# A change to a kernel

A Trainium2 kernel in Tile for eight cores. Each change is traced through the code before it is run; then its result is given, and at the end why.

## The inputs

From the reference program:

~~~python
D_MODEL = 1024
BATCH = 1
SEQ = 256
DEPTH = 2
D_FF = 2816
CONV_K = 4
SSM_EXPAND = 2
SSM_INNER = SSM_EXPAND * D_MODEL
SSM_HEAD_DIM = 64
SSM_HEADS = SSM_INNER // SSM_HEAD_DIM
SSM_GROUPS = 4
SSM_STATE = 128
SSM_CONV_DIM = SSM_INNER + 2 * SSM_GROUPS * SSM_STATE
SSM_CHUNK = 128
DN_HEADS = 8
DN_HEAD_K = 128
DN_HEAD_V = 128
DN_K_DIM = DN_HEADS * DN_HEAD_K
DN_V_DIM = DN_HEADS * DN_HEAD_V
DN_CONV_DIM = 2 * DN_K_DIM + DN_V_DIM
DN_CHUNK = 64
IN_SPLIT_SIZES = (SSM_INNER, SSM_CONV_DIM, SSM_HEADS,
                  DN_CONV_DIM, DN_V_DIM, DN_HEADS, DN_HEADS,
                  D_MODEL, D_MODEL)
IN_DIM = sum(IN_SPLIT_SIZES)
EPS = 1e-6
kernel_name = "hybrid_ssd_gdn_macaron_trunk"
_drawn_inputs = setup_float32
def setup_float32(seed: int = 0) -> dict:
    key = jax.random.key(0)
    k = jax.random.split(key, 23)
    f32 = jnp.float32
    def dense(kk, shape, fan_in):
        return jax.random.normal(kk, shape, f32) * fan_in ** -0.5
    def gain(kk, shape):
        return 1.0 + 0.02 * jax.random.normal(kk, shape, f32)
    def dt_bias(kk, shape):
        u = jax.random.uniform(kk, shape, f32)
        dt = jnp.exp(u * (math.log(0.1) - math.log(1e-3)) + math.log(1e-3))
        return dt + jnp.log(-jnp.expm1(-dt))
    def a_log(kk, shape):
        return jnp.log(jax.random.uniform(kk, shape, f32, 1.0, 16.0))
    L = DEPTH
    return {
        "x": jax.random.normal(k[0], (BATCH, SEQ, D_MODEL), f32),
        "ffn1_norm": gain(k[1], (L, D_MODEL)),
        "ffn1_w_in": dense(k[2], (L, D_MODEL, 2 * D_FF), D_MODEL),
        "ffn1_w_out": dense(k[3], (L, D_FF, D_MODEL), D_FF),
        "mix_norm": gain(k[4], (L, D_MODEL)),
        "w_in": dense(k[5], (L, D_MODEL, IN_DIM), D_MODEL),
        "ssm_conv_w": dense(k[6], (L, CONV_K, SSM_CONV_DIM), CONV_K),
        "ssm_conv_b": 0.02 * jax.random.normal(k[7], (L, SSM_CONV_DIM), f32),
        "ssm_dt_bias": dt_bias(k[8], (L, SSM_HEADS)),
        "ssm_a_log": a_log(k[9], (L, SSM_HEADS)),
        "ssm_d": 1.0 + 0.1 * jax.random.normal(k[10], (L, SSM_HEADS), f32),
        "ssm_norm": gain(k[11], (L, SSM_INNER)),
        "ssm_w_branch": dense(k[12], (L, SSM_INNER, D_MODEL), SSM_INNER),
        "dn_conv_w": dense(k[13], (L, CONV_K, DN_CONV_DIM), CONV_K),
        "dn_dt_bias": dt_bias(k[14], (L, DN_HEADS)),
        "dn_a_log": a_log(k[15], (L, DN_HEADS)),
        "dn_norm": gain(k[16], (L, DN_HEAD_V)),
        "dn_w_branch": dense(k[17], (L, DN_V_DIM, D_MODEL), DN_V_DIM),
        "w_out": dense(k[18], (L, D_MODEL, D_MODEL), D_MODEL),
        "ffn2_norm": gain(k[19], (L, D_MODEL)),
        "ffn2_w_in": dense(k[20], (L, D_MODEL, 2 * D_FF), D_MODEL),
        "ffn2_w_out": dense(k[21], (L, D_FF, D_MODEL), D_FF),
        "final_norm": gain(k[22], (D_MODEL,)),
    }
def setup_float32(seed=0):
    import zlib
    import numpy as np
    out = dict(_drawn_inputs(seed))
    spreads = {}
    factors = {'ffn1_norm': 3.879,
     'ssm_conv_b': 2.948,
     'ssm_norm': 17.561,
     'dn_norm': 29.208,
     'ffn2_norm': 5.748,
     'final_norm': 7.957}
    for name, (base, spread) in spreads.items():
        noise = np.random.default_rng([zlib.crc32(name.encode()), seed]).standard_normal(out[name].shape)
        drawn = base * np.exp(spread * noise) if base else spread * noise
        out[name] = __import__('jax').numpy.asarray(drawn.astype(out[name].dtype))
    for name, factor in factors.items():
        out[name] = (out[name] * factor).astype(out[name].dtype)
    return out
def setup_inputs():
    return {k: jnp.asarray(v).astype(jnp.bfloat16) for k, v in setup_float32(0).items()}
~~~

## The kernel

This version passes the check below. Parts that the changes do not touch are left out, as marked.

~~~python
import numpy as np
import ml_dtypes
from concourse import mybir
import concourse.bass as bass
AF = mybir.ActivationFunctionType
ALU = mybir.AluOpType
AX = mybir.AxisListType
BF = mybir.dt.bfloat16
F32 = mybir.dt.float32
C8 = ("core_a", "core_b", "hbm")
GROUPS = [list(range(8))]
L = 2
EPS = 1e-6
def input_shard_spec():
    return {
        "ffn1_w_out": (None, C8, None),
        "ffn2_w_out": (None, C8, None),
        "ssm_dt_bias": (None, C8),
        "ssm_a_log": (None, C8),
        "ssm_d": (None, C8),
        "dn_dt_bias": (None, C8),
        "dn_a_log": (None, C8),
# ... lines 23 to 48 left out
ENG = mybir.EngineType
TICK = 8192 / 2.4
class Ham:
    def __init__(self):
        self.tick, self.cols, self.streak = 0, 0, 0
    def add(self, t, cols):
        k = int((t + 8700) / TICK)
        while self.tick < k:
            self.streak = self.streak + 1 if self.cols >= 3060 else 0
            self.cols = 0
            self.tick += 1
        self.cols += cols
        cyc = (1 / 1.2, 1 / 2.4, 1 / 1.95)[min(self.streak, 2)]
        return max(25, cols * cyc)
HOP = {"PE": 180, "DVE": 90, "ACT": 90, "POOL": 100, "SP": 0}
class Op:
    __slots__ = ("eng", "cost", "lat", "dma", "fn", "deps", "order", "tail", "bias", "nd", "succ", "ready", "start", "end", "key", "load", "gate", "inst", "send", "slack", "cols", "warm", "bank")
class Rec:
    def __init__(self, tc):
        self.tc, self.nc = tc, tc.nc
        self.ops, self.w, self.r, self.touch, self.tags = [], {}, {}, {}, {}
        self.bias = 0
        self.last_sp = None
        self.streams = {}
    def alloc(self, tag, bufs, tile):
        self.tags.setdefault((tag, bufs), []).append(tile.name)
        return tile
    @staticmethod
    def span(ap):
        n = ap.tensor.name
        if n.startswith("bank"):
            return n, 0, 1 << 30
        pairs = list(ap.ap)
        ps = pairs[0][0]
        lo = ap.offset % ps if ps else 0
        return n, lo, lo + 1 + sum((c - 1) * st for st, c in pairs[1:])
    def add(self, eng, cost, reads, writes, fn, lat=0, dma=None, after=()):
        op = Op()
        op.eng, op.cost, op.fn, op.lat, op.dma, op.bias = eng, cost, fn, lat, dma, self.bias
        op.deps, op.order = set(after), set()
        op.load, op.gate, op.inst, op.send, op.cols, op.warm = False, None, None, False, 0, 0
        i = len(self.ops)
        for ap in reads:
            n, lo, hi = self.span(ap)
            op.deps.update(j for a, b, j in self.w.get(n, ()) if a < hi and lo < b)
        for ap in writes:
            n, lo, hi = self.span(ap)
            op.deps.update(j for a, b, j in self.w.get(n, ()) if a < hi and lo < b)
            op.deps.update(j for a, b, j in self.r.get(n, ()) if a < hi and lo < b)
        for ap in reads:
            n, lo, hi = self.span(ap)
            self.r.setdefault(n, []).append((lo, hi, i))
            self.touch.setdefault(n, []).append(i)
        for ap in writes:
            n, lo, hi = self.span(ap)
            if not n.startswith("bank"):
                self.w[n] = [t for t in self.w.get(n, ()) if not (lo <= t[0] and t[1] <= hi)]
                self.r[n] = [t for t in self.r.get(n, ()) if not (lo <= t[0] and t[1] <= hi)]
            self.w.setdefault(n, []).append((lo, hi, i))
            self.touch.setdefault(n, []).append(i)
        op.deps.discard(i)
        if eng == "SP":
            if self.last_sp is not None:
                op.order.add(self.last_sp)
            self.last_sp = i
        self.ops.append(op)
        return i
    def place(self):
        ops = self.ops
        for (tag, bufs), names in self.tags.items():
            names = [n for n in names if n in self.touch]
            for k, n in enumerate(names):
# ... lines 121 to 226 left out
    def issue(self, placed):
        ops = self.ops
        with self.tc.manual_schedule(engines={ENG.PE, ENG.DVE, ENG.Activation, ENG.Pool, ENG.SP}):
            for i in placed:
# ... lines 231 to 236 left out
                if ops[i].gate is not None:
                    self.tc.add_manual_dep(ops[i].inst, ops[ops[i].gate].inst.name, mybir.DependencyInfo(
                        mybir.DependencyClass.Sync, mybir.DependencyReason.DATA), reason="behind the send")
class RecEng:
    WR = ("out", "accum_out")
    def __init__(self, rec, eng, real):
        self.rec, self.eng, self.real = rec, eng, real
# ... lines 244 to 254 left out
            psum = any(v.tensor.name.startswith("bank") for v in aps.values())
# ... lines 256 to 273 left out
    def __init__(self, rec):
        nc = rec.nc
        self.vector = RecEng(rec, "DVE", nc.vector)
        self.scalar = RecEng(rec, "ACT", nc.scalar)
        self.gpsimd = RecEng(rec, "POOL", nc.gpsimd)
        self.inline_tensor = nc.inline_tensor
        self.real = nc
class Bank:
    def __init__(self, K, tile, tag, f32):
        self.K, self.tile, self.first = K, tile, True
        self.tag, self.f32, self.used = tag, f32, 0
    def __getitem__(self, key):
        return self.tile[key]
    def mm(self, out, lhsT, rhs, stop=False):
        K = self.K
        start, self.first = self.first, False
        n = out.free_size()
        cost = max(25, 0.56 * n) * (4 if rhs.dtype == F32 else 1)
        i = K.rec.add("PE", cost, [lhsT, rhs], [out], lambda: K.rnc.tensor.matmul(
            out, lhsT=lhsT, rhs=rhs, start=start, stop=stop, skip_group_check=True))
        K.rec.ops[i].cols = n * (4 if rhs.dtype == F32 else 1)
        K.rec.ops[i].bank = self
        self.used = max(self.used, out.offset % 512 + n)
    def tr(self, out, in_, ident):
        self.first = False
        i = self.K.rec.add("PE", 70, [in_, ident], [out], lambda: self.K.rnc.tensor.transpose(out, in_, ident))
        self.K.rec.ops[i].cols = 128
        self.K.rec.ops[i].bank = self
class Kern:
    STOP = None
    DOUBLE = {"PQ", "YX", "Wn", "macc", "rstd1", "sqd", "h0", "h1", "ss0", "ss1"}
    def __init__(self, tc, ins, outs, wp, cp, ap, ap1, pp, pd):
        self.rec = Rec(tc)
        self.rnc, rnc = tc.nc, RecNC(self.rec)
        self.hf = 0
        self.pd = pd
        self.tc, self.nc, self.ins, self.out = tc, rnc, ins, outs[0]
        self.wp, self.cp, self.ap, self.ap1, self.pp = wp, cp, ap, ap1, pp
    def bank(self, shape=(128, 512), dt=F32, kind="P"):
        pool = self.pp if kind == "P" else self.pd
        tag = f"{kind}{self.hf}"
        return Bank(self, self.rec.alloc(tag, 2, pool.tile(list(shape), dt, name="bank", tag=tag)), tag, dt == F32)
    def warm(self):
        for b in self.rec.live.values():
            if b.f32 and b.used <= 384:
                self.rnc.tensor.matmul(b.tile[:, 384:512], lhsT=self.onesb[:], rhs=self.onesb[:], start=False, stop=False, skip_group_check=True)
                return
    def t(self, shape, dt, name):
        pool = self.ap if name in self.DOUBLE else self.ap1
        tag = f"{name}_{self.hf}"
        return self.rec.alloc(tag, 2 if pool is self.ap else 1, pool.tile(list(shape), dt, name=name, tag=tag))
    @property
    def hf(self):
        return self._hf
    @hf.setter
    def hf(self, v):
        self._hf = v
        self.rec.bias = 2500 * (1 - v)
    def dma(self, out, in_, dur=None, eng="SP"):
        if dur is None:
            nb = in_.free_size() * in_.shape[0] * (4 if in_.dtype == F32 else 2)
            run = 1
            for st, c in reversed(list(in_.ap)):
                if st != run:
                    break
                run *= c
            run *= 4 if in_.dtype == F32 else 2
            dur = max(10, nb / 335.0 * max(1.0, 512.0 / run) if run >= 64 else nb / run * 0.45)
        sb = [v for v in (in_,) if self.is_sb(v)], [v for v in (out,) if self.is_sb(v)]
        q = self.rnc.sync if eng == "SP" else self.rnc.gpsimd
        return self.rec.add(eng, 380 if eng == "SP" else 500, sb[0], sb[1], lambda: q.dma_start(out=out, in_=in_), lat=900, dma=dur)
    def is_sb(self, ap):
        return ap.tensor.name not in self.ext
    def load_x(self):
        nc, ins, cp = self.nc, self.ins, self.cp
        self.x = cp.tile([128, 2, 1024], BF, name="x")
        self.nrm0 = cp.tile([8, 128], BF, name="nrm0")
        self.ncol0 = cp.tile([128, 8], F32, name="ncol0")
        self.xo = cp.tile([128, 2, 128], BF, name="xo")
        self.cb = cp.tile([128, 8, 128], BF, name="cb")
# ... lines 354 to 359 left out
        def later(i):
            if i == 2:
                self.dma(out=self.x[:, 1, :], in_=ins["x"][0, 128:256, :])
            if i == 6:
                self.dma(out=self.xo[:], in_=ins["x"][0].rearrange("(a p) f -> p a f", p=128)[:, :, bass.ds(pid * 128, 128)])
                self.dma(out=self.cb[:, 1:8, :].rearrange("p a b -> p (a b)"), in_=tcb[:, 128:1024])
        self.load_ffn(0, "ffn1", later)
        self.epsc = cp.tile([128, 1], F32, name="epsc")
        nc.vector.memset(self.epsc[:], EPS)
        self.onesb = cp.tile([128, 128], BF, name="onesb")
        nc.vector.memset(self.onesb[:], 1.0)
        self.one_f = cp.tile([128, 1], F32, name="one_f")
        nc.vector.memset(self.one_f[:], 1.0)
        self.ident = self.cb[:, 0, :]
# ... lines 374 to 380 left out
    def alloc_weights(self):
# ... lines 382 to 384 left out
        for n in ("ffn1", "ffn2"):
            f[n + "g"] = wp.tile([128, 8, 384], BF, name=f"{n}g")
            f[n + "u"] = wp.tile([128, 8, 384], BF, name=f"{n}u")
            f[n + "o"] = wp.tile([128, 3, 1024], BF, name=f"{n}o")
# ... lines 389 to 393 left out
        w["bs"] = wp.tile([128, 16, 128], BF, name="wbs")
        w["bd"] = wp.tile([128, 8, 128], BF, name="wbd")
        w["o"] = wp.tile([128, 8, 128], BF, name="wo")
        self.rec.bias = 0
        for l in range(L):
            w = dict(f)
            w["c"] = [wp.tile([128, 8, 256], BF, name=f"wx{l}")] + [
                wp.tile([128, 8, 128], BF, name=f"w{s}{l}") for s in ("B", "C", "q", "k", "v", "zd", "gd")]
            w["zg"] = wp.tile([128, 8, 384], BF, name=f"wzg{l}")
            w["sm"] = wp.tile([128, 8, 6], BF, name=f"wsm{l}")
            self.W.append(w)
    def wdma(self, out, in_):
        op = self.rec.ops[self.dma(out=out, in_=in_)]
        op.load, op.slack = True, self.slack
        if self.behind is not None:
            op.order.add(self.behind)
    def load_ffn(self, l, f, hook=lambda i: None):
        nc, ins, w, pid = self.nc, self.ins, self.W[l], self.pid
# ... lines 412 to 423 left out
    def load_mix(self, l):
        nc, ins, w, pid = self.nc, self.ins, self.W[l], self.pid
        src = ins["w_in"][l].rearrange("(k p) f -> p k f", p=128)
        grp = self.grp
        def ld(dst, off, n):
            step = 8 if l or n < 128 else 4
            for k in range(0, 8, step):
                self.wdma(dst[:, k:k + step, :], src[:, k:k + step, bass.ds(off, n)])
# ... lines 432 to 436 left out
    def load_mix1(self, l):
        src, w, pid, grp = self.ins["w_in"][l].rearrange("(k p) f -> p k f", p=128), self.W[l], self.pid, self.grp
        def ld(dst, off, n):
            step = 8 if l or n < 128 else 4
            for k in range(0, 8, step):
                self.wdma(dst[:, k:k + step, :], src[:, k:k + step, bass.ds(off, n)])
# ... lines 443 to 449 left out
    def load_mix2(self, l):
        nc, ins, w = self.nc, self.ins, self.W[l]
        self.wdma(w["bs"][:].rearrange("p (c t) f -> p c t f", t=2), ins["ssm_w_branch"][l].rearrange("(c p t) f -> p c t f", p=128, t=2))
        self.wdma(w["bd"][:], ins["dn_w_branch"][l].rearrange("(k p) f -> p k f", p=128))
        self.wdma(w["o"][:], ins["w_out"][l].rearrange("(k p) f -> p k f", p=128))
    def load_params(self):
        nc, ins, cp, pid, grp = self.nc, self.ins, self.cp, self.pid_a, self.grp_a
        self.rows = rows = cp.tile([56, 128], BF, name="prows")
        self.norm = norm = cp.tile([16, 128], BF, name="pnorm")
        nc.vector.memset(norm[:], 0.0)
        self.nrow = nrow = cp.tile([2, 256], BF, name="nrow")
        self.brow = cp.tile([128, L, 512], BF, name="brow")
        nc.vector.memset(self.brow[:], 0.0)
        self.srow = srow = cp.tile([1, L, 16], BF, name="srow")
        nc.vector.memset(srow[:], 0.0)
        def q(out, in_):
            self.dma(out=out, in_=in_, eng="POOL", dur=12)
        q(norm[0:2, :], ins["mix_norm"][:, :])
        q(norm[2:4, :], ins["ffn2_norm"][:, :])
        q(norm[4:6, :], ins["ffn1_norm"][:, bass.ds(pid * 128, 128)])
        q(norm[6:8, :], ins["dn_norm"][:, :])
        q(norm[12:13, :], ins["final_norm"][:].unsqueeze(0))
        cw = ins["ssm_conv_w"].rearrange("l k c -> (l k) c")
        dw = ins["dn_conv_w"].rearrange("l k c -> (l k) c")
        q(rows[0:16, :], cw[:, bass.ds(pid * 256, 256)].rearrange("r (t c) -> t r c", t=2))
        q(rows[16:32, :], cw[:, 2048:3072].rearrange("r (t c) -> t r c", t=2)[:, :, bass.ds(grp * 128, 128)])
        q(rows[32:56, :], dw.rearrange("r (t c) -> t r c", t=3)[:, :, bass.ds(pid * 128, 128)])
        q(nrow[:, :], ins["ssm_norm"][:, :])
        q(srow[:, :, 0:4], ins["ssm_dt_bias"][:, :].unsqueeze(0))
        q(srow[:, :, 4:5], ins["dn_dt_bias"][:, :].unsqueeze(0))
        q(srow[:, :, 6:10], ins["ssm_a_log"][:, :].unsqueeze(0))
        q(srow[:, :, 10:11], ins["dn_a_log"][:, :].unsqueeze(0))
        q(srow[:, :, 11:15], ins["ssm_d"][:, :].unsqueeze(0))
        cbias = ins["ssm_conv_b"][:, :].unsqueeze(0)
        q(self.brow[0:1, :, 0:256], cbias[:, :, bass.ds(pid * 256, 256)])
        q(self.brow[0:1, :, 256:384], cbias[:, :, bass.ds(grp * 128 + 2048, 128)])
        q(self.brow[0:1, :, 384:512], cbias[:, :, bass.ds(grp * 128 + 2560, 128)])
    def prep_norms(self):
        nc, cp = self.nc, self.cp
        self.onesc = cp.tile([128, 1], BF, name="onesc")
        nc.vector.memset(self.onesc[:], 1.0)
        self.hf = 1
        b = self.bank((128, 1024), BF, kind="D")
        b.tr(b[:, 0:16], self.norm[:], self.ident[0:16, 0:16])
        self.pcol = cp.tile([128, 16], F32, name="pcol")
        nc.vector.tensor_copy(out=self.pcol[:], in_=b[:, 0:16])
    def prep_params(self):
        nc, cp, rows, nrow, srow = self.nc, self.cp, self.rows, self.nrow, self.srow
        self.hf = 1
        self.onesr = cp.tile([1, 128], BF, name="onesr")
        nc.vector.memset(self.onesr[:], 1.0)
        b = self.bank((128, 1024), BF, kind="D")
        b.tr(b[:, 0:56], rows[:], self.ident[0:56, 0:56])
        for t in range(2):
            b.tr(b[:, 56 + 2 * t:58 + 2 * t], nrow[:, t::2], self.ident[0:2, 0:2])
        self.pcb = cp.tile([128, 56], BF, name="pcb")
        nc.vector.tensor_copy(out=self.pcb[:], in_=b[:, 0:56])
        self.nsc = cp.tile([128, 4], F32, name="nsc")
        nc.vector.tensor_copy(out=self.nsc[:], in_=b[:, 56:60])
        b = self.bank(kind="D")
        b.mm(b[:, 0:32], self.onesr[:], srow[:].rearrange("p a b -> p (a b)"), stop=True)
        self.sb = cp.tile([128, L, 16], F32, name="sbc")
        nc.vector.tensor_copy(out=self.sb[:].rearrange("p a b -> p (a b)"), in_=b[:, 0:32])
        self.nega = cp.tile([128, L, 5], F32, name="nega")
        nc.scalar.activation(out=self.nega[:], in_=self.sb[:, :, 6:11], func=AF.Exp)
        nc.vector.tensor_scalar(out=self.nega[:], in0=self.nega[:], scalar1=-1.0, scalar2=None, op0=ALU.mult)
        self.diag, self.dI = {}, {}
    def make_diag(self, l):
        nc, cp = self.nc, self.cp
        if True:
            if l == 0:
                self.diag_t = cp.tile([128, 7, 4, 128], BF, name="diag"), cp.tile([128, 4, 128], BF, name="dI")
            d, e = self.diag_t
            for t in (4, 5, 6, 0, 1, 2, 3):
                eng = nc.vector if t > 3 and not l else nc.gpsimd
                c = 8 * t + 4 * l
                eng.tensor_mul(out=d[:, t, :, :], in0=self.ident.unsqueeze(1).broadcast_to([128, 4, 128]),
                                     in1=self.pcb[:, c:c + 4].unsqueeze(2).broadcast_to([128, 4, 128]))
            nc.gpsimd.tensor_mul(out=e[:], in0=self.ident.unsqueeze(1).broadcast_to([128, 4, 128]),
                                 in1=self.sb[:, l, 11:15].unsqueeze(2).broadcast_to([128, 4, 128]))
            self.diag[l] = d
            self.dI[l] = e
    def xbuf(self, shape, name, hf):
        key = f"{name}{hf}"
        if key not in self.bufs:
            self.bufs[key] = self.cp.tile(list(shape), BF, name=f"x_{key}")
        return self.bufs[key]
    def exchange(self, hf, dst, src, st, **kw):
        slot = self.slots
        self.slots += 1
        def go():
            cc = self.cc
            inc = cc.remote_dma_broadcast_einops(dst, src, remote_sem=cc.sems[slot], **kw)
            return cc.wait_inc(cc.sems[slot], inc, acquire=[dst])
        nb = dst.free_size() * 128 * 2
        i = self.rec.add("POOL", 130, [src], [dst], go, lat=300, dma=nb / 360.0)
        self.rec.ops[i].send = True
        self.sent = i
    def gather(self, hf, dst, src, st="s"):
        self.exchange(hf, dst, src, st, repeat="R p f -> S p R f")
    def alltoall(self, hf, dst, src):
        self.exchange(hf, dst, src, "s", rearrange="R p S f -> S p R f")
    def rstd(self, ss, n, cnt=1):
        nc = self.nc
        lg = self.t([128, cnt], F32, f"lg{cnt}")
        nc.scalar.activation(out=lg[:], in_=ss, func=AF.Ln, scale=1.0 / n, bias=self.epsc[:])
        r = self.t([128, cnt], F32, f"rstd{cnt}")
        nc.scalar.activation(out=r[:], in_=lg[:], func=AF.Exp, scale=-0.5)
        return r
    def inv1p(self, e):
        n = e.shape[-1] if len(e.shape) == 2 else e.shape[1] * e.shape[2]
        f = self.t([128, 512], F32, "lnf")
        v = f[:, 0:n] if len(e.shape) == 2 else f[:, 0:n].rearrange("p (a b) -> p a b", a=e.shape[1])
        self.nc.scalar.activation(out=v, in_=e, func=AF.Ln, bias=self.one_f[:])
        self.nc.scalar.activation(out=e, in_=v, func=AF.Exp, scale=-1.0)
    def hilo(self, x, n, name):
        nc = self.nc
        p = self.t([128, 2, n], BF, name)
        nc.vector.tensor_copy(out=p[:, 0, :], in_=x[:])
        nc.vector.tensor_sub(out=p[:, 1, :], in0=x[:], in1=p[:, 0, :])
        return p
    def rowbc(self, r, hf):
        self.hf = hf
        b = self.bank(kind="D")
        p = self.hilo(r, 1, "rhl")
        for i in range(2):
            b.mm(b[:, 0:128], p[:, i, 0:1].broadcast_to([128, 128]), self.ident, stop=(i == 1))
        R = self.t([128, 128], F32, f"R{hf}")
        self.nc.scalar.activation(out=R[:], in_=b[:, 0:128], func=AF.Copy)
        return R
    def stage0(self, hf):
        self.hf = hf
        nc = self.nc
        sq = self.t([128, 1024], BF, "lnf")
        ss = self.t([128, 1], F32, f"ss0{hf}")
# ... lines 585 to 590 left out
        hT = self.xbuf([128, 8, 130], "hT", hf)
        for q in range(2):
            b = self.bank((128, 1024), BF)
            for k in range(4):
                b.tr(b[:, k * 128:(k + 1) * 128], self.x[:, hf, (4 * q + k) * 128:(4 * q + k + 1) * 128], self.ident)
            nc.vector.tensor_mul(out=hT[:, 4 * q:4 * q + 4, 0:128], in0=b[:, 0:512].rearrange("p (k t) -> p k t", k=4),
                                 in1=self.ncol0[:, 4 * q:4 * q + 4].unsqueeze(2).broadcast_to([128, 4, 128]))
        R = self.rowbc(r, hf)
        b = self.bank((128, 1024), BF, kind="D")
        b.tr(b[:, 0:128], self.xo[:, hf, :], self.ident)
        h = self.t([128, 128], F32, f"h{hf}")
        nc.vector.tensor_copy(out=h[:], in_=b[:, 0:128])
        return dict(hT=hT, r=r, R=R, h=h)
    def hsend(self, hf, h, col, final=False):
        self.hf = hf
        nc = self.nc
        pay = self.t([128, 130], BF, f"pay{hf}")
        w = self.pcol[:, col:col + 1]
        if final:
            hw = self.t([128, 128], BF, "hwf")
            nc.vector.tensor_scalar(out=hw[:], in0=h[:], scalar1=w, scalar2=None, op0=ALU.mult)
            b = self.bank((128, 1024), BF)
            b.tr(b[:, 0:128], hw[:], self.ident)
            nc.vector.tensor_copy(out=pay[:, 0:128], in_=b[:, 0:128])
        else:
            nc.vector.tensor_scalar(out=pay[:, 0:128], in0=h[:], scalar1=w, scalar2=None, op0=ALU.mult)
        sq = self.t([128, 128], BF, f"hsq{hf}")
        nc.scalar.activation(out=sq[:], in_=h[:], func=AF.Square)
        b = self.bank()
        b.mm(b[:, 0:1], sq[:], self.onesc[:], stop=True)
        nc.vector.tensor_copy(out=pay[:, 128:129], in_=b[:, 0:1])
        nc.vector.tensor_sub(out=pay[:, 129:130], in0=b[:, 0:1], in1=pay[:, 128:129])
        hT = self.xbuf([128, 8, 130], "hT", hf)
        self.gather(hf, hT[:], pay[:])
        ss = self.t([128, 1], F32, f"ss{hf}")
        nc.vector.tensor_reduce(out=ss[:], in_=hT[:, :, 128:130], axis=AX.XY, op=ALU.add)
        r = self.rstd(ss[:], 1024)
        d = dict(hT=hT, r=r, h=h)
        if not final:
            d["R"] = self.rowbc(r, hf)
        return d
    def ffn(self, l, f, hf, st):
        self.hf = hf
        nc, w = self.nc, self.W[l]
        hT, R, Rb = st["hT"], st["R"], st["R"]
        g, u = self.bank(), self.bank()
        for b, wt in ((g, w[f + "g"]), (u, w[f + "u"])):
            for m in range(3):
                for k in range(8):
                    b.mm(b[:, m * 128:(m + 1) * 128], wt[:, k, m * 128:(m + 1) * 128], hT[:, k, 0:128], stop=(m == 2 and k == 7))
        v3 = lambda b: b[:, 0:384].rearrange("p (m t) -> p m t", m=3)
        G = self.t([128, 3, 128], BF, "fG")
        nc.vector.tensor_mul(out=G[:], in0=v3(g), in1=R[:].unsqueeze(1).broadcast_to([128, 3, 128]))
        Gc = self.t([128, 3, 128], BF, "fC")
        nc.vector.tensor_scalar(out=Gc[:], in0=G[:], scalar1=-80.0, scalar2=None, op0=ALU.max)
        E = self.t([128, 3, 128], BF, "fE")
        nc.scalar.activation(out=E[:], in_=Gc[:], func=AF.Exp, scale=-1.0)
        GR = self.t([128, 3, 128], BF, "fS")
        nc.vector.tensor_mul(out=GR[:], in0=G[:], in1=Rb[:].unsqueeze(1).broadcast_to([128, 3, 128]))
        P = self.t([128, 3, 128], BF, "fP")
        nc.vector.tensor_mul(out=P[:], in0=v3(u), in1=GR[:])
        H = self.t([128, 3, 128], BF, "fH")
        self.inv1p(E[:])
        nc.vector.tensor_mul(out=H[:], in0=P[:], in1=E[:])
        pay = self.t([128, 8, 128], BF, f"rsp{hf}")
        q0 = 0
        for q, nm in enumerate((4, 4)):
            o = self.bank(kind="D")
            for m in range(nm):
                for k in range(3):
                    o.mm(o[:, m * 128:(m + 1) * 128], w[f + "o"][:, k, (q0 + m) * 128:(q0 + m + 1) * 128], H[:, k, :], stop=(m == nm - 1 and k == 2))
            dst = pay[:, q0:q0 + nm, :].rearrange("p m t -> p (m t)")
            q0 += nm
            if q % 2 == 0:
                nc.scalar.activation(out=dst, in_=o[:, 0:nm * 128], func=AF.Copy)
            else:
                nc.vector.tensor_copy(out=dst, in_=o[:, 0:nm * 128])
        rec = self.xbuf([128, 8, 128], "rsr", hf)
        self.alltoall(hf, rec[:], pay[:])
        s = self.bank()
        for r_ in range(8):
# ... lines 672 to 674 left out
        return h
    def proj(self, l, hf, st, tiles, kind):
        b = self.bank(kind=kind)
        for i, (wt, o) in enumerate(tiles):
            for k in range(8):
                b.mm(b[:, i * 128:(i + 1) * 128], wt[:, k, o:o + 128], st["hT"][:, k, 0:128], stop=(i == len(tiles) - 1 and k == 7))
        return b
    def evac_raw(self, b, n, raw, R, hf, carry, name):
        nc = self.nc
        nc.vector.tensor_mul(out=raw[:, :, 3:131], in0=b[:, 0:n * 128].rearrange("p (m t) -> p m t", m=n),
                             in1=R[:].unsqueeze(1).broadcast_to([128, n, 128]))
        if hf == 0:
            nc.gpsimd.memset(raw[:, :, 0:3], 0.0)
            carry[name] = raw
        else:
            nc.gpsimd.tensor_copy(out=raw[:, :, 0:3], in_=carry[name][:, :, 128:131])
    def silu(self, b, n, name):
        nc = self.nc
        T = self.t([128, n], BF, "cT%d" % n)
        nc.scalar.activation(out=T[:], in_=b[:, 0:n], func=AF.Exp, scale=-1.0)
        self.inv1p(T[:])
        S = self.t([128, n], BF, name)
        nc.vector.tensor_mul(out=S[:], in0=b[:, 0:n], in1=T[:])
        return S
    def mix_a(self, l, hf, st, carry):
        self.hf = hf
# ... lines 701 to 712 left out
        self.hf = hf
# ... lines 714 to 749 left out
        c.update(beta=beta, sp=sp, la=la, nac=nac, dec=dec, dte=dte, eac=eac)
    def mix_x(self, l, hf, st, c, carry):
        self.hf = hf
# ... lines 753 to 777 left out
    def mix_z(self, l, hf, st, c):
        self.hf = hf
# ... lines 780 to 785 left out
        TZ = self.t([128, 384], BF, "TZ")
# ... lines 787 to 790 left out
        c.update(TZ=TZ, sz=sz)
    def mix_zd(self, l, hf, st, c):
        self.hf = hf
# ... lines 794 to 799 left out
        Td = self.t([128, 256], BF, "Td")
        nc.scalar.activation(out=Td[:], in_=zd[:], func=AF.Exp, scale=-1.0)
        self.inv1p(Td[:])
        szd = self.t([128, 128], BF, "szd")
        nc.vector.tensor_mul(out=szd[:], in0=zd[:, 0:128], in1=Td[:, 0:128])
        c.update(szd=szd, gd=Td)
    def mix_y(self, l, hf, st, c, carry):
        self.hf = hf
        nc = self.nc
        yg, ssy = self.ssd(l, hf, c["xB"], c["BC"], c["sp"], c["dte"], c["eac"], c["dec"], c["sz"], st["r"], carry)
        py = self.t([128, 258], BF, "ypay")
        bT = self.bank((128, 1024), BF)
        for t in range(2):
            bT.tr(bT[:, t * 128:(t + 1) * 128], yg[:, t::2], self.ident)
        for t in range(2):
            i = 2 * t + l
            nc.vector.tensor_scalar(out=py[:, t * 128:(t + 1) * 128], in0=bT[:, t * 128:(t + 1) * 128],
                                    scalar1=self.nsc[:, i:i + 1], scalar2=None, op0=ALU.mult)
        nc.vector.tensor_copy(out=py[:, 256:257], in_=ssy[:])
        nc.vector.tensor_sub(out=py[:, 257:258], in0=ssy[:], in1=py[:, 256:257])
        yv = self.xbuf([128, 8, 258], "yv", hf)
        self.gather(hf, yv[:], py[:], "t")
        c["yv"] = yv
    def mix_o(self, l, hf, st, c, bo):
        self.hf = hf
        nc = self.nc
        sq = self.t([128, 128], BF, "osq")
        nc.scalar.activation(out=sq[:], in_=bo[:, 0:128], func=AF.Square)
        bs = self.bank(kind="D")
        bs.mm(bs[:, 0:128], self.onesb, sq[:], stop=True)
        ro = self.rstd(bs[:, 0:128], 128.0, 128)
        gz = self.t([128, 128], F32, "gz")
        nc.vector.tensor_mul(out=gz[:], in0=ro[:], in1=c["szd"][:])
        pd = self.t([128, 128], BF, "dpay")
        nc.vector.scalar_tensor_tensor(out=pd[:], in0=bo[:, 0:128], scalar=self.pcol[:, 6 + l:7 + l], in1=gz[:], op0=ALU.mult, op1=ALU.mult)
        dv = self.xbuf([128, 8, 128], "dv", hf)
        self.gather(hf, dv[:], pd[:])
        c["dv"] = dv
# ... lines 838 to 840 left out
        for hf in range(2):
# ... lines 842 to 844 left out
        for hf in range(2):
# ... lines 846 to 851 left out
    def ssd(self, l, hf, xB, BC, dtx, dte, eac, dec, sz, r, carry):
        nc = self.nc
        bcb = self.bank()
        bcb.mm(bcb[:, 0:128], BC[:, 0:128], BC[:, 128:256], stop=True)
        cbs = self.t([128, 128], BF, "cbs")
        nc.scalar.activation(out=cbs[:], in_=bcb[:, 0:128], func=AF.Copy)
        Mt = self.t([128, 4, 128], BF, "Mt")
        nc.vector.tensor_mul(out=Mt[:], in0=dec[:, 0:4, :], in1=cbs[:].unsqueeze(1).broadcast_to([128, 4, 128]))
        xdt = self.t([128, 4, 64], BF, "xdt")
        x4 = xB[:, 0:256].rearrange("p (h d) -> p h d", h=4)
        bc4 = lambda a: a.unsqueeze(2).broadcast_to([128, 4, 64])
        nc.vector.tensor_mul(out=xdt[:], in0=x4, in1=bc4(dtx[:, 0:4]))
        by = self.bank()
        for h in range(4):
            o = by[:, h * 64:(h + 1) * 64]
            by.mm(o, Mt[:, h, :], xdt[:, h, :])
            by.mm(o, self.dI[l][:, h, :], xB[:, h * 64:(h + 1) * 64], stop=(hf == 0 and h == 3))
        if hf == 0:
            xde = self.t([128, 4, 64], BF, "xde")
            nc.vector.tensor_mul(out=xde[:], in0=xdt[:], in1=bc4(dte[:, 0:4]))
            bs = self.bank()
            bs.mm(bs[:, 0:256], xB[:, 256:384], xde[:].rearrange("p h d -> p (h d)"), stop=True)
            S0 = self.t([128, 256], BF, "S0")
            nc.scalar.activation(out=S0[:], in_=bs[:, 0:256], func=AF.Copy)
            carry["S0"] = S0
        else:
            bo = self.bank()
            bo.mm(bo[:, 0:256], BC[:, 128:256], carry["S0"][:], stop=True)
            yo = self.t([128, 4, 64], BF, "yo")
            nc.vector.tensor_mul(out=yo[:], in0=bo[:, 0:256].rearrange("p (h d) -> p h d", h=4), in1=bc4(eac[:, 0:4]))
            by.mm(by[:, 0:256], self.ident, yo[:].rearrange("p h d -> p (h d)"), stop=True)
        yg = self.t([128, 256], BF, f"yg{hf}")
        nc.vector.scalar_tensor_tensor(out=yg[:], in0=by[:, 0:256], scalar=r[:, 0:1], in1=sz[:, 0:256], op0=ALU.mult, op1=ALU.mult)
        sq = self.t([128, 256], BF, "ysq")
        ssy = self.t([128, 1], F32, f"ssy{hf}")
        nc.scalar.activation(out=sq[:], in_=yg[:], func=AF.Square, accum_out=ssy[:])
        return yg, ssy
    def deltanet(self, l, hf, c, carry):
        self.hf = hf
        nc, qkv, beta, dte, eac, dec = self.nc, c["qkv"], c["beta"], c["dte"], c["eac"], c["dec"]
        sqd = self.t([128, 128], BF, "sqd")
        ss = self.t([128, 2], F32, "ssqk")
# ... lines 894 to 914 left out
        PQ = self.t([128, 2, 128], BF, "PQ")
# ... lines 916 to 919 left out
        YX = self.t([128, 2, 128], BF, "YX")
        nc.vector.tensor_sub(out=YX[:], in0=self.ident2, in1=PQ[:])
        fl = lambda a: a.rearrange("p a b -> p (a b)")
        def square(PQ, full):
            b = self.bank(kind="D")
            b.mm(b[:, 0:128], PQ[:, 1, :], PQ[:, 0, :], stop=not full)
            if full:
                b.mm(b[:, 128:256], PQ[:, 0, :], PQ[:, 1, :], stop=True)
            n = 256 if full else 128
            PQ = self.t([128, 2, 128], BF, "PQ")
            nc.vector.tensor_copy(out=fl(PQ[:])[:, 0:n], in_=b[:, 0:n])
            return PQ
        def apply(PQ, YX, full=True):
            n = 256 if full else 128
            b = self.bank(kind="D")
            b.mm(b[:, 0:n], self.ident, fl(YX[:])[:, 0:n])
            b.mm(b[:, 0:128], YX[:, 1, :], PQ[:, 0, :], stop=not full)
            if full:
                b.mm(b[:, 128:256], PQ[:, 0, :], YX[:, 1, :], stop=True)
            YX = self.t([128, 2, 128], BF, "YX")
            nc.scalar.activation(out=fl(YX[:])[:, 0:n], in_=b[:, 0:n], func=AF.Copy)
            return YX
        for lev in range(3):
            PQ = square(PQ, lev < 2)
            YX = apply(PQ, YX)
# ... lines 945 to 947 left out
        PQ = self.t([128, 2, 128], BF, "PQ")
        nc.scalar.activation(out=fl(PQ[:]), in_=b[:, 0:256], func=AF.Copy, scale=-1.0)
        for lev in range(3):
            if lev:
                PQ = square(PQ, lev < 2)
            YX = apply(PQ, YX, lev < 2)
# ... lines 954 to 968 left out
        if hf == 0:
# ... lines 970 to 975 left out
            carry["Sd"] = Sd
        bo = self.bank(kind="D")
        bo.mm(bo[:, 0:128], vn[:], A2[:, 1, :], stop=(hf == 0))
        if hf == 1:
            bo.mm(bo[:, 0:128], qe[:], self.ident, stop=True)
        return bo
    def merge(self, l, hf, mx, st):
        self.hf = hf
        nc, w, yv = self.nc, self.W[l], mx["yv"]
        ssg = self.t([128, 4], F32, "ssg")
        nc.vector.tensor_reduce(out=ssg[:], in_=yv[:, :, 256:258].rearrange("p (g c) o -> p g c o", c=2), axis=AX.XY, op=ALU.add)
        rg = self.rstd(ssg[:], 512.0, 4)
        bs = self.bank()
        for c in range(8):
            for t in range(2):
                kt = 2 * c + t
                bs.mm(bs[:, (c // 2) * 128:(c // 2 + 1) * 128], yv[:, c, t * 128:(t + 1) * 128], w["bs"][:, kt, :], stop=(kt == 15))
        acc = None
        for g in range(4):
# ... lines 995 to 1012 left out
        pay = self.t([128, 128], BF, f"mpay{hf}")
# ... lines 1014 to 1022 left out
    def finish(self, hf, st):
        self.hf = hf
        nc = self.nc
        o = self.t([128, 8, 128], BF, "lnf")
        nc.vector.tensor_scalar(out=o[:], in0=st["hT"][:, :, 0:128], scalar1=st["r"][:, 0:1], scalar2=None, op0=ALU.mult)
        self.dma(out=self.out[0, hf * 128:(hf + 1) * 128, :], in_=o[:].rearrange("p a b -> p (a b)"))
# ... lines 1029 to 1034 left out
        self.bufs, self.slots = {}, 0
# ... lines 1036 to 1041 left out
        st = [self.stage0(hf) for hf in range(2)]
# ... lines 1043 to 1080 left out
        for hf in range(2):
# ... lines 1082 to 1088 left out
def kernel(tc, ins, outs):
    with (
        tc.sbuf_pool(name="wpool", bufs=1) as wp,
        tc.sbuf_pool(name="cpool", bufs=1) as cp,
        tc.sbuf_pool(name="apool", bufs=2) as ap,
        tc.sbuf_pool(name="apool1", bufs=1) as ap1,
        tc.psum_pool(name="ppool", bufs=2) as pp,
        tc.psum_pool(name="dpool", bufs=2) as pd,
    ):
        Kern(tc, ins, outs, wp, cp, ap, ap1, pp, pd).run()
~~~

## The check

Each version is built for the chip and then run in the instruction-level simulator with its race detector on. The run must end, and the outputs must be finite and agree with the reference within bounds. A version can fail by a data race, a semaphore race, a deadlock, NaN or inf, wrong values, a read of memory that it has not written, or a refusal by the build. The simulator fills memory that was never written with NaN and refuses most reads of bytes that still belong to an earlier tile. Tile gives a tile its slot at its first write; tiles of one tag take their slots in the order in which the code first writes them, while other ready work may be reordered; a deadlock over slots is found when the kernel is built.

## Change 1, to the kernel above

~~~diff
--- before.py
+++ after.py
@@ -75,36 +75,34 @@
         return tile
     @staticmethod
     def span(ap):
-        n = ap.tensor.name
-        if n.startswith("bank"):
-            return n, 0, 1 << 30
-        pairs = list(ap.ap)
+        if ap.tensor.name.startswith("bank"):
+            return ap.tensor.name, 0, 1 << 30, 0, 128
+        pairs, size = list(ap.ap), 4 if ap.dtype == F32 else 2
         ps = pairs[0][0]
         lo = ap.offset % ps if ps else 0
-        return n, lo, lo + 1 + sum((c - 1) * st for st, c in pairs[1:])
+        p = ap.offset // ps if ps else 0
+        return ap.tensor.name, lo * size, (lo + 1 + sum((c - 1) * st for st, c in pairs[1:])) * size, p, p + pairs[0][1]
     def add(self, eng, cost, reads, writes, fn, lat=0, dma=None, after=()):
         op = Op()
         op.eng, op.cost, op.fn, op.lat, op.dma, op.bias = eng, cost, fn, lat, dma, self.bias
         op.deps, op.order = set(after), set()
         op.load, op.gate, op.inst, op.send, op.cols, op.warm = False, None, None, False, 0, 0
         i = len(self.ops)
-        for ap in reads:
-            n, lo, hi = self.span(ap)
-            op.deps.update(j for a, b, j in self.w.get(n, ()) if a < hi and lo < b)
-        for ap in writes:
-            n, lo, hi = self.span(ap)
-            op.deps.update(j for a, b, j in self.w.get(n, ()) if a < hi and lo < b)
-            op.deps.update(j for a, b, j in self.r.get(n, ()) if a < hi and lo < b)
-        for ap in reads:
-            n, lo, hi = self.span(ap)
-            self.r.setdefault(n, []).append((lo, hi, i))
+        def hit(lst, lo, hi, p, q):
+            return (t[4] for t in lst if t[0] < hi and lo < t[1] and t[2] < q and p < t[3])
+        rd, wr = [self.span(ap) for ap in reads], [self.span(ap) for ap in writes]
+        for n, *box in rd + wr:
+            op.deps.update(hit(self.w.get(n, ()), *box))
+        for n, *box in wr:
+            op.deps.update(hit(self.r.get(n, ()), *box))
+        for n, *box in rd:
+            self.r.setdefault(n, []).append((*box, i))
             self.touch.setdefault(n, []).append(i)
-        for ap in writes:
-            n, lo, hi = self.span(ap)
+        for n, lo, hi, p, q in wr:
             if not n.startswith("bank"):
-                self.w[n] = [t for t in self.w.get(n, ()) if not (lo <= t[0] and t[1] <= hi)]
-                self.r[n] = [t for t in self.r.get(n, ()) if not (lo <= t[0] and t[1] <= hi)]
-            self.w.setdefault(n, []).append((lo, hi, i))
+                for d in (self.w, self.r):
+                    d[n] = [t for t in d.get(n, ()) if not (lo <= t[0] and t[1] <= hi and p <= t[2] and t[3] <= q)]
+            self.w.setdefault(n, []).append((lo, hi, p, q, i))
             self.touch.setdefault(n, []).append(i)
         op.deps.discard(i)
         if eng == "SP":
@@ -454,13 +452,12 @@
         self.wdma(w["o"][:], ins["w_out"][l].rearrange("(k p) f -> p k f", p=128))
     def load_params(self):
         nc, ins, cp, pid, grp = self.nc, self.ins, self.cp, self.pid_a, self.grp_a
-        self.rows = rows = cp.tile([56, 128], BF, name="prows")
-        self.norm = norm = cp.tile([16, 128], BF, name="pnorm")
-        nc.vector.memset(norm[:], 0.0)
-        self.nrow = nrow = cp.tile([2, 256], BF, name="nrow")
+        self.rows = rows = cp.tile([128, 128], BF, name="prows")
+        nc.vector.memset(rows[:], 0.0)
+        norm = rows[56:72, :]
         self.brow = cp.tile([128, L, 512], BF, name="brow")
         nc.vector.memset(self.brow[:], 0.0)
-        self.srow = srow = cp.tile([1, L, 16], BF, name="srow")
+        self.srow = srow = cp.tile([128, L, 16], BF, name="srow")
         nc.vector.memset(srow[:], 0.0)
         def q(out, in_):
             self.dma(out=out, in_=in_, eng="POOL", dur=12)
@@ -474,12 +471,12 @@
         q(rows[0:16, :], cw[:, bass.ds(pid * 256, 256)].rearrange("r (t c) -> t r c", t=2))
         q(rows[16:32, :], cw[:, 2048:3072].rearrange("r (t c) -> t r c", t=2)[:, :, bass.ds(grp * 128, 128)])
         q(rows[32:56, :], dw.rearrange("r (t c) -> t r c", t=3)[:, :, bass.ds(pid * 128, 128)])
-        q(nrow[:, :], ins["ssm_norm"][:, :])
-        q(srow[:, :, 0:4], ins["ssm_dt_bias"][:, :].unsqueeze(0))
-        q(srow[:, :, 4:5], ins["dn_dt_bias"][:, :].unsqueeze(0))
-        q(srow[:, :, 6:10], ins["ssm_a_log"][:, :].unsqueeze(0))
-        q(srow[:, :, 10:11], ins["dn_a_log"][:, :].unsqueeze(0))
-        q(srow[:, :, 11:15], ins["ssm_d"][:, :].unsqueeze(0))
+        q(rows[72:76, :], ins["ssm_norm"].rearrange("l (c t) -> t l c", t=2))
+        q(srow[0:1, :, 0:4], ins["ssm_dt_bias"][:, :].unsqueeze(0))
+        q(srow[0:1, :, 4:5], ins["dn_dt_bias"][:, :].unsqueeze(0))
+        q(srow[0:1, :, 6:10], ins["ssm_a_log"][:, :].unsqueeze(0))
+        q(srow[0:1, :, 10:11], ins["dn_a_log"][:, :].unsqueeze(0))
+        q(srow[0:1, :, 11:15], ins["ssm_d"][:, :].unsqueeze(0))
         cbias = ins["ssm_conv_b"][:, :].unsqueeze(0)
         q(self.brow[0:1, :, 0:256], cbias[:, :, bass.ds(pid * 256, 256)])
         q(self.brow[0:1, :, 256:384], cbias[:, :, bass.ds(grp * 128 + 2048, 128)])
@@ -490,24 +487,17 @@
         nc.vector.memset(self.onesc[:], 1.0)
         self.hf = 1
         b = self.bank((128, 1024), BF, kind="D")
-        b.tr(b[:, 0:16], self.norm[:], self.ident[0:16, 0:16])
-        self.pcol = cp.tile([128, 16], F32, name="pcol")
-        nc.vector.tensor_copy(out=self.pcol[:], in_=b[:, 0:16])
-    def prep_params(self):
-        nc, cp, rows, nrow, srow = self.nc, self.cp, self.rows, self.nrow, self.srow
-        self.hf = 1
-        self.onesr = cp.tile([1, 128], BF, name="onesr")
-        nc.vector.memset(self.onesr[:], 1.0)
-        b = self.bank((128, 1024), BF, kind="D")
-        b.tr(b[:, 0:56], rows[:], self.ident[0:56, 0:56])
-        for t in range(2):
-            b.tr(b[:, 56 + 2 * t:58 + 2 * t], nrow[:, t::2], self.ident[0:2, 0:2])
+        b.tr(b[:, 0:128], self.rows[:], self.ident)
+        self.pcol = cp.tile([128, 20], F32, name="pcol")
+        nc.vector.tensor_copy(out=self.pcol[:], in_=b[:, 56:76])
+        self.nsc = self.pcol[:, 16:20]
         self.pcb = cp.tile([128, 56], BF, name="pcb")
         nc.vector.tensor_copy(out=self.pcb[:], in_=b[:, 0:56])
-        self.nsc = cp.tile([128, 4], F32, name="nsc")
-        nc.vector.tensor_copy(out=self.nsc[:], in_=b[:, 56:60])
+    def prep_params(self):
+        nc, cp, srow = self.nc, self.cp, self.srow
+        self.hf = 1
         b = self.bank(kind="D")
-        b.mm(b[:, 0:32], self.onesr[:], srow[:].rearrange("p a b -> p (a b)"), stop=True)
+        b.mm(b[:, 0:32], self.onesb[:], srow[:].rearrange("p a b -> p (a b)"), stop=True)
         self.sb = cp.tile([128, L, 16], F32, name="sbc")
         nc.vector.tensor_copy(out=self.sb[:].rearrange("p a b -> p (a b)"), in_=b[:, 0:32])
         self.nega = cp.tile([128, L, 5], F32, name="nega")
@@ -532,8 +522,10 @@
     def xbuf(self, shape, name, hf):
         key = f"{name}{hf}"
         if key not in self.bufs:
-            self.bufs[key] = self.cp.tile(list(shape), BF, name=f"x_{key}")
-        return self.bufs[key]
+            if shape[-1] % 128:
+                shape = [*shape[:-1], shape[-1] // 2]
+            self.bufs[key] = self.cp.tile(list(shape), F32 if shape[-1] % 128 else BF, name=f"x_{key}")
+        return self.bufs[key][:].bitcast(BF)
     def exchange(self, hf, dst, src, st, **kw):
         slot = self.slots
         self.slots += 1
@@ -541,7 +533,7 @@
             cc = self.cc
             inc = cc.remote_dma_broadcast_einops(dst, src, remote_sem=cc.sems[slot], **kw)
             return cc.wait_inc(cc.sems[slot], inc, acquire=[dst])
-        nb = dst.free_size() * 128 * 2
+        nb = dst.free_size() * 128 * (4 if dst.dtype == F32 else 2)
         i = self.rec.add("POOL", 130, [src], [dst], go, lat=300, dma=nb / 360.0)
         self.rec.ops[i].send = True
         self.sent = i
@@ -604,7 +596,7 @@
     def hsend(self, hf, h, col, final=False):
         self.hf = hf
         nc = self.nc
-        pay = self.t([128, 130], BF, f"pay{hf}")
+        pay = self.t([128, 65], F32, f"pay{hf}")[:].bitcast(BF)
         w = self.pcol[:, col:col + 1]
         if final:
             hw = self.t([128, 128], BF, "hwf")
@@ -618,12 +610,11 @@
         nc.scalar.activation(out=sq[:], in_=h[:], func=AF.Square)
         b = self.bank()
         b.mm(b[:, 0:1], sq[:], self.onesc[:], stop=True)
-        nc.vector.tensor_copy(out=pay[:, 128:129], in_=b[:, 0:1])
-        nc.vector.tensor_sub(out=pay[:, 129:130], in0=b[:, 0:1], in1=pay[:, 128:129])
+        nc.vector.tensor_copy(out=pay[:, 128:130].bitcast(F32), in_=b[:, 0:1])
         hT = self.xbuf([128, 8, 130], "hT", hf)
-        self.gather(hf, hT[:], pay[:])
+        self.gather(hf, hT[:].bitcast(F32), pay[:].bitcast(F32))
         ss = self.t([128, 1], F32, f"ss{hf}")
-        nc.vector.tensor_reduce(out=ss[:], in_=hT[:, :, 128:130], axis=AX.XY, op=ALU.add)
+        nc.vector.tensor_reduce(out=ss[:], in_=hT[:, :, 128:130].bitcast(F32), axis=AX.XY, op=ALU.add)
         r = self.rstd(ss[:], 1024)
         d = dict(hT=hT, r=r, h=h)
         if not final:
@@ -648,23 +639,24 @@
         GR = self.t([128, 3, 128], BF, "fS")
         nc.vector.tensor_mul(out=GR[:], in0=G[:], in1=Rb[:].unsqueeze(1).broadcast_to([128, 3, 128]))
         P = self.t([128, 3, 128], BF, "fP")
-        nc.vector.tensor_mul(out=P[:], in0=v3(u), in1=GR[:])
         H = self.t([128, 3, 128], BF, "fH")
         self.inv1p(E[:])
-        nc.vector.tensor_mul(out=H[:], in0=P[:], in1=E[:])
+        nc.vector.tensor_mul(out=P[:], in0=v3(u), in1=GR[:])
+        for ms in (slice(0, 2), slice(2, 3)):
+            nc.vector.tensor_mul(out=H[:, ms, :], in0=P[:, ms, :], in1=E[:, ms, :])
         pay = self.t([128, 8, 128], BF, f"rsp{hf}")
-        q0 = 0
-        for q, nm in enumerate((4, 4)):
-            o = self.bank(kind="D")
-            for m in range(nm):
-                for k in range(3):
-                    o.mm(o[:, m * 128:(m + 1) * 128], w[f + "o"][:, k, (q0 + m) * 128:(q0 + m + 1) * 128], H[:, k, :], stop=(m == nm - 1 and k == 2))
-            dst = pay[:, q0:q0 + nm, :].rearrange("p m t -> p (m t)")
-            q0 += nm
-            if q % 2 == 0:
-                nc.scalar.activation(out=dst, in_=o[:, 0:nm * 128], func=AF.Copy)
+        os = [self.bank(kind="D") for q in range(2)]
+        for ks in ((0, 1), (2,)):
+            for q, o in enumerate(os):
+                for m in range(4):
+                    for k in ks:
+                        o.mm(o[:, m * 128:(m + 1) * 128], w[f + "o"][:, k, (4 * q + m) * 128:(4 * q + m + 1) * 128], H[:, k, :], stop=(m == 3 and k == 2))
+        for q, o in enumerate(os):
+            dst = pay[:, 4 * q:4 * q + 4, :].rearrange("p m t -> p (m t)")
+            if q:
+                nc.scalar.activation(out=dst, in_=o[:, :], func=AF.Copy)
             else:
-                nc.vector.tensor_copy(out=dst, in_=o[:, 0:nm * 128])
+                nc.vector.tensor_copy(out=dst, in_=o[:, :])
         rec = self.xbuf([128, 8, 128], "rsr", hf)
         self.alltoall(hf, rec[:], pay[:])
         s = self.bank()
@@ -807,7 +799,7 @@
         self.hf = hf
         nc = self.nc
         yg, ssy = self.ssd(l, hf, c["xB"], c["BC"], c["sp"], c["dte"], c["eac"], c["dec"], c["sz"], st["r"], carry)
-        py = self.t([128, 258], BF, "ypay")
+        py = self.t([128, 129], F32, "ypay")[:].bitcast(BF)
         bT = self.bank((128, 1024), BF)
         for t in range(2):
             bT.tr(bT[:, t * 128:(t + 1) * 128], yg[:, t::2], self.ident)
@@ -815,10 +807,9 @@
             i = 2 * t + l
             nc.vector.tensor_scalar(out=py[:, t * 128:(t + 1) * 128], in0=bT[:, t * 128:(t + 1) * 128],
                                     scalar1=self.nsc[:, i:i + 1], scalar2=None, op0=ALU.mult)
-        nc.vector.tensor_copy(out=py[:, 256:257], in_=ssy[:])
-        nc.vector.tensor_sub(out=py[:, 257:258], in0=ssy[:], in1=py[:, 256:257])
+        nc.vector.tensor_copy(out=py[:, 256:258].bitcast(F32), in_=ssy[:])
         yv = self.xbuf([128, 8, 258], "yv", hf)
-        self.gather(hf, yv[:], py[:], "t")
+        self.gather(hf, yv[:].bitcast(F32), py[:].bitcast(F32), "t")
         c["yv"] = yv
     def mix_o(self, l, hf, st, c, bo):
         self.hf = hf
@@ -983,7 +974,7 @@
         self.hf = hf
         nc, w, yv = self.nc, self.W[l], mx["yv"]
         ssg = self.t([128, 4], F32, "ssg")
-        nc.vector.tensor_reduce(out=ssg[:], in_=yv[:, :, 256:258].rearrange("p (g c) o -> p g c o", c=2), axis=AX.XY, op=ALU.add)
+        nc.vector.tensor_reduce(out=ssg[:], in_=yv[:, :, 256:258].bitcast(F32).rearrange("p (g c) o -> p g (c o)", c=2), axis=AX.X, op=ALU.add)
         rg = self.rstd(ssg[:], 512.0, 4)
         bs = self.bank()
         for c in range(8):
~~~

### Trace

1. The diff, in order.
 - `span`: returns byte bounds plus a partition box; banks stay whole.
 - `add`: overlap, pruning and tuples go to five fields.
 - `load_params`: `rows` grows to 128 partitions and is zeroed; `norm` becomes `rows[56:72, :]`; `nrow` becomes rows 72 to 75; `srow` gets 128 partitions.
 - `prep_norms`/`prep_params`: one transpose feeds `pcol` (20 columns), `nsc` and `pcb`; `onesb` replaces `onesr`.
 - `xbuf`: F32 tiles for widths 130 and 258, returned as a BF view.
 - `exchange`: byte count by dtype.
 - `hsend`, `mix_y`, `merge`: the statistic travels as one F32 instead of two BF parts.
 - `ffn`: `H` in two pieces, two D banks open together, evacuation engines swapped.

2. Does the new overlap test lose an edge? `hit` requires `t[0] < hi and lo < t[1] and t[2] < q and p < t[3]` on `(lo, hi, p, q, i)`, and `(*box, i)` has that order. Every read and write is tested against `self.w`, and writes also against `self.r`. An entry is dropped only if the new write covers it in both directions; the new write was given an edge to it first, so later users remain ordered through it. Banks keep `0, 1 << 30, 0, 128` and are never pruned. Other users of these lists, if any, are in lines left out.

3. Do two dtypes of one tensor agree? For `hT` as BF the partition step is 8*130 = 1040 elements, as F32 520. Slice `hT[:, :, 128:130]` in F32 starts at element 64 with step 65: bytes 256 to (64+1+7*65)*4 = 2080. The whole write covers 0 to 2080. Overlap is found, and the name is the tensor's own. For `pay`, the statistic is bytes 256 to 260 and the data 0 to 256; the send reads 0 to 260 and depends on both. Byte scaling is what makes this hold.

4. Who writes each row of `rows`? The memset covers 128 partitions; each DMA box lies inside it, so each waits for the memset. Rows 0-15, 16-31 and 32-55 are the conv weights; `norm[0:2]` is rows 56-57, up to `norm[12:13]` at row 68; rows 72-75 are ssm_norm. The transpose reads partitions 0 to 128, so it depends on the memset, not pruned by partial boxes, and every DMA. Rows 69-71 and 76-127 are zero, so no NaN enters the transpose.

5. Is the ssm_norm order the same? `"l (c t) -> t l c"` puts (t, l) at row 72 + 2t + l. After the transpose it is column 72 + 2t + l; `pcol` copies 56 to 76, so it is pcol column 16 + 2t + l, and `nsc` column `i = 2 * t + l`. The old code wrote column 56 + 2t + l from `nrow[:, t::2]`: same values. `pcol` 0 to 15 keeps the norms, so `6 + l` still means dn_norm.

6. Is that DMA legal? Its source's last dim steps 2 elements, giving 4*128 = 512 runs of 2 bytes. The Trainium skill's DMA page says a non-contiguous last dim lowers to one descriptor per element: slow, not wrong. 512 is small. The [4,128] destination against [2,2,128] resembles `rows[0:16, :]` against [2,8,128]. A builder check on tiny runs is not visible.

7. Is `pcb` made before `make_diag`? It moved to `prep_norms`; the call order is in `run`, left out. Nothing printed shows a read before it.

8. The `srow` matmul: `onesb` is [128,128] of ones, `srow` [128, 32] with row 0 filled and rows 1-127 zero. The sum over 128 partitions is row 0 exactly. `onesb` is set in `load_x`. Both operands are BF and the output takes 32 fp32 columns. This holds.

9. `xbuf` by hand: 130 % 128 = 2, so width 65, and 65 % 128 is nonzero, so F32; 258 gives 129, F32; 128 stays BF. Bytes are unchanged (260, 516, 256 per core). The key keeps one tile. `stage0` writes only 0:128 of `hT`, and the printed uses of that state read 0:128.

10. F32 payload: `tensor_copy(out=pay[:, 128:130].bitcast(F32), ...)` starts at byte 256, a multiple of 4. After the gather the reduce of [128, 8, 1] over XY sums eight F32 partials; formerly sixteen BF parts. More exact. Two finite BF values read as one F32 word are finite, since the upper one sets the exponent, so a transfer typed F32 meets no NaN. Source and destination are both F32, and `acquire=[dst]` names the same tensor. Send order and slots are unchanged, as is the chain by which reads of `hT` precede the next all-to-all.

11. `merge`: `yv[:, :, 256:258].bitcast(F32)` is [128, 8, 1] with step 129. `(c o)` joins c (step 129) with o of size 1. Does the join need contiguity? With one element in o the merged index is c alone with step 129, expressible as one pair. A strict library could refuse it; nothing printed says so. The sum per g is over two cores, as before, into F32.

12. `ffn`: `H[:, 0:2, :]` and `H[:, 2:3, :]` cover three blocks. Matmuls with k = 0, 1 read bytes 0 to 512, k = 2 reads 512 to 768; each gets its own edge. `P` is written before both pieces.

13. Accumulation: in each bank the first matmul (m=0, k=0) has `start=True`. By the Trainium skill's PSUM page it clears the bank's bits, so m = 1, 2, 3 at k=0 overwrite and k = 1 adds. The second pass, k = 2, adds with bits set. No second start falls into either bank, and whole-bank edges keep the order within a bank. The last matmul, m=3 and k=2, has stop.

14. Slots: tag `D{hf}` has two buffers; the two `os` banks take both. First writes are os[0], then os[1], in order of allocation. No other D bank of that half is requested inside `ffn` before their evacuation, and earlier ones such as that of `rowbc` end with their copy. No cycle appears. Could `warm` write into them? It needs `b.used <= 384`; recorded use is 384 + 128 = 512, so they are skipped.

15. Evacuation: `o[:, :]` is 512 columns, all written; vector takes pay blocks 0-3, scalar 4-7. Separate banks, one reader each.

16. Space: `norm`, `nrow`, `onesr` and `nsc` go and `pcol` grows 16 bytes, since a tile with few partitions already reserves all 128. The total falls.

17. Weighing: no printed line yields a fault. The riskiest access is the mixed-dtype one on `hT` and `yv`, closed by the `* size` bounds in `span`. What remains is builder acceptance of the `(c o)` merge, of the bitcasts and of the 2-byte DMA, and names used in lines left out. The forecast is a pass.

Verdict before the run: it passes the check (chance of passing: 80 in 100).

### Result

The version passed the check.

## Why change 1 passed

A near version produced NaN or inf:

~~~text
concourse.bass_interp.WorkerFailure: Worker process crashed during simulation: 2 (exit code 1), 8 (exit code 1)
Worker 2 raised bass_rust.NonfiniteError: pay0_221 has 1 nan elements, 0.006009615384615385%
(The other workers' errors are in this exception's `raised`, and on stderr.)
~~~

From that version to this one:

~~~diff
--- before.py
+++ after.py
@@ -523,6 +523,8 @@
         key = f"{name}{hf}"
         if key not in self.bufs:
-            self.bufs[key] = self.cp.tile(list(shape), BF, name=f"x_{key}")
-        return self.bufs[key]
+            if shape[-1] % 128:
+                shape = [*shape[:-1], shape[-1] // 2]
+            self.bufs[key] = self.cp.tile(list(shape), F32 if shape[-1] % 128 else BF, name=f"x_{key}")
+        return self.bufs[key][:].bitcast(BF)
     def exchange(self, hf, dst, src, st, **kw):
         slot = self.slots
@@ -532,5 +534,5 @@
             inc = cc.remote_dma_broadcast_einops(dst, src, remote_sem=cc.sems[slot], **kw)
             return cc.wait_inc(cc.sems[slot], inc, acquire=[dst])
-        nb = dst.free_size() * 128 * 2
+        nb = dst.free_size() * 128 * (4 if dst.dtype == F32 else 2)
         i = self.rec.add("POOL", 130, [src], [dst], go, lat=300, dma=nb / 360.0)
         self.rec.ops[i].send = True
@@ -595,5 +597,5 @@
         self.hf = hf
         nc = self.nc
-        pay = self.t([128, 130], BF, f"pay{hf}")
+        pay = self.t([128, 65], F32, f"pay{hf}")[:].bitcast(BF)
         w = self.pcol[:, col:col + 1]
         if final:
@@ -611,5 +613,5 @@
         nc.vector.tensor_copy(out=pay[:, 128:130].bitcast(F32), in_=b[:, 0:1])
         hT = self.xbuf([128, 8, 130], "hT", hf)
-        self.gather(hf, hT[:], pay[:])
+        self.gather(hf, hT[:].bitcast(F32), pay[:].bitcast(F32))
         ss = self.t([128, 1], F32, f"ss{hf}")
         nc.vector.tensor_reduce(out=ss[:], in_=hT[:, :, 128:130].bitcast(F32), axis=AX.XY, op=ALU.add)
@@ -798,5 +800,5 @@
         nc = self.nc
         yg, ssy = self.ssd(l, hf, c["xB"], c["BC"], c["sp"], c["dte"], c["eac"], c["dec"], c["sz"], st["r"], carry)
-        py = self.t([128, 258], BF, "ypay")
+        py = self.t([128, 129], F32, "ypay")[:].bitcast(BF)
         bT = self.bank((128, 1024), BF)
         for t in range(2):
@@ -808,5 +810,5 @@
         nc.vector.tensor_copy(out=py[:, 256:258].bitcast(F32), in_=ssy[:])
         yv = self.xbuf([128, 8, 258], "yv", hf)
-        self.gather(hf, yv[:], py[:], "t")
+        self.gather(hf, yv[:].bitcast(F32), py[:].bitcast(F32), "t")
         c["yv"] = yv
     def mix_o(self, l, hf, st, c, bo):
~~~

In `hsend` a raw F32 sum sits beside bfloat16 data in one payload. In the near version the tile was `self.t([128, 130], BF, f"pay{hf}")`, while `pay[:, 128:130].bitcast(F32)` already received the F32 word. Its low 16 bits are arbitrary mantissa bits; read as a bfloat16 element they can have an all-ones exponent and be a NaN. The message fits: 1 of 128*130 = 16640 elements is 0.0060096 %, so `pay0_221` was counted in bfloat16 elements. Whether the write or the send raised it, the message does not say; likely the send, `self.gather(hf, hT[:], pay[:])`.

Here the tile is `[128, 65], F32`, viewed as bfloat16 only for the data, and the gather passes `.bitcast(F32)` at both ends. An F32 word made of two finite bfloat16 values takes its exponent from the upper one, so it is finite; the statistic is itself a finite F32. `xbuf` does the same for the receiving buffer, and `mix_y` for `ypay`. The printed readers of `hT` as bfloat16 stop at `0:128`.

The rule that decides is the simulator's non-finite check, known from the message. The bytes sent are the same in both versions and no printed reader uses the halves, so a chip would likely be unharmed; not run.

The trace in hindsight. The forecast was right. Step 10 comes nearest: "a transfer typed F32 meets no NaN". It is correct, and the F32 gather is what the near version lacked. It never said that the low half of the F32 statistic, typed bfloat16, can be a NaN, and step 17 put the main risk in the `span` bounds instead.

Step 4's list of zero rows omits 64 to 67, which the memset also covers, so its conclusion stands.

The pass settles the builder doubts of steps 6, 11 and 17: the 2-byte source runs, the `(c o)` merge and the bitcasts were accepted. Step 7 rested on the call order in `run`, which is left out.

To carry over. When raw F32 bits are packed into a bfloat16 payload, check the dtype under which the tile and the transfer are tested for non-finite values: an F32 view of finite bfloat16 pairs is finite, but a bfloat16 view of an F32 word's low half need not be.
